# A change to a kernel

A Trainium2 kernel in raw Bass for eight cores. Each change is traced through the code before it is run; then its result is given, and at the end why.

## The inputs

From the reference program:

~~~python
D_MODEL = 1024
BATCH = 8
SEQ = 2048
DEPTH = 1
DEC_BATCH = 128
DEC_SEQ = 8
PAST_LEN = 16384
PAGE_SIZE = 128
D_A = D_MODEL
D_B = D_MODEL
K_A = 3
K_B = 31
PLE_DIM = 256
EPS = 1e-6
LN_EPS = 1e-5
SPLITS = [D_A, 2 * D_A, 3 * D_A, 4 * D_A,
          4 * D_A + D_B, 4 * D_A + 2 * D_B, 4 * D_A + 3 * D_B,
          4 * D_A + 3 * D_B + D_MODEL]
D_IN = 4 * D_A + 3 * D_B + 2 * D_MODEL
kernel_name = "hybrid_shortconv_conformer_conv_decoder_step"
def setup_inputs(seed: int = 0) -> dict:
    key = jax.random.key(seed)
    ks = jax.random.split(key, 24)
    f32 = jnp.float32
    def nrm(k, shape, scale):
        return jax.random.normal(k, shape, f32) * scale
    return {
        "x_prompt": nrm(ks[0], (BATCH, SEQ, D_MODEL), 1.0),
        "x_sample": nrm(ks[1], (DEC_BATCH, DEC_SEQ, D_MODEL), 1.0),
        "state_conv_a": nrm(ks[2], (DEPTH, DEC_BATCH, K_A - 1, D_A), 1.0),
        "state_conv_b": nrm(ks[3], (DEPTH, DEC_BATCH, K_B - 1, D_B), 0.5),
        "p_prompt": nrm(ks[4], (DEPTH, BATCH, SEQ, PLE_DIM), 1.0),
        "p_sample": nrm(ks[5], (DEPTH, DEC_BATCH, DEC_SEQ, PLE_DIM), 1.0),
        "g_mix": 1.0 + nrm(ks[6], (DEPTH, D_MODEL), 0.02),
        "w_in": nrm(ks[7], (DEPTH, D_MODEL, D_IN), D_MODEL ** -0.5),
        "w_conv_a": nrm(ks[8], (DEPTH, K_A, D_A), K_A ** -0.5),
        "w_out_a": nrm(ks[9], (DEPTH, D_A, D_MODEL), D_A ** -0.5),
        "w_conv_b": nrm(ks[10], (DEPTH, K_B, D_B), K_B ** -0.5),
        "b_conv_b": nrm(ks[11], (DEPTH, D_B), 0.02),
        "ln_g": 1.0 + nrm(ks[12], (DEPTH, D_B), 0.02),
        "ln_b": nrm(ks[13], (DEPTH, D_B), 0.02),
        "w_out_b": nrm(ks[14], (DEPTH, D_B, D_MODEL), D_B ** -0.5),
        "w_o": nrm(ks[15], (DEPTH, D_MODEL, D_MODEL), D_MODEL ** -0.5),
        "w_pe": nrm(ks[16], (DEPTH, PLE_DIM, D_MODEL), PLE_DIM ** -0.5),
        "g_ple": 1.0 + nrm(ks[17], (DEPTH, D_MODEL), 0.02),
        "w_pg": nrm(ks[18], (DEPTH, D_MODEL, D_MODEL), D_MODEL ** -0.5),
        "g_final": 1.0 + nrm(ks[19], (D_MODEL,), 0.02),
    }
~~~

## The kernel

This version passes the check below. Parts that the changes do not touch are left out, as marked.

~~~python
import contextlib
import itertools
import numpy as np
import concourse.bass as bass
import concourse.mybir as mybir
from concourse.bass_utils import run_bass_kernel_spmd
F32 = mybir.dt.float32
BF16 = mybir.dt.bfloat16
AF = mybir.ActivationFunctionType
ALU = mybir.AluOpType
D = 1024
NCH = 8
KB = 31
EPS = 1e-6
LN_EPS = 1e-5
NTOK = 2176
V_GMIX, V_GPLE, V_BCONV, V_LNG, V_LNB = 0, 8, 16, 24, 32
V_WCA = 40
NV = 64
NPH = 8
NBL = 256
NQ = 8
NLAG = 5
NWIN = 336
CHUNKS = [(0, 512), (512, 512), (1024, 512), (1536, 512), (2048, 128)]
class Sched:
    def __init__(self, nc):
        self.nc = nc
        self.ops = []
        self.last_writer = {}
        self.readers = {}
        self.chan_count = {}
        self.inherit = {}
    def alias(self, new, old):
        got = set()
        for r in old:
            w = self.last_writer.get(r)
            if w is not None:
                got.add(w)
            got.update(self.readers.get(r, {}).values())
            got |= self.inherit.get(r, set())
        for r in new:
            self.inherit[r] = self.inherit.get(r, set()) | got
    def add(self, eng, fn, reads=(), writes=(), dma=None):
        idx = len(self.ops)
        chan = eng if dma is None else ("dma", dma)
        deps = set()
        raw = set()
        for r in reads:
            w = self.last_writer.get(r)
            if w is not None:
                deps.add(w)
                raw.add(w)
        for r in writes:
            deps |= self.inherit.pop(r, set())
            w = self.last_writer.get(r)
            if w is not None:
                deps.add(w)
            for rd in self.readers.get(r, {}).values():
                deps.add(rd)
        keep = set()
        for d in deps:
            o = self.ops[d]
            if o["chan"] == eng and dma is None:
                if eng == "pe":
                    continue
            keep.add(d)
        for r in reads:
            self.readers.setdefault(r, {})[chan] = idx
        for r in writes:
            self.last_writer[r] = idx
            self.readers[r] = {}
        seq = None
        if dma is not None:
            seq = self.chan_count.get(chan, 0) + 1
            self.chan_count[chan] = seq
        self.ops.append(dict(eng=eng, chan=chan, fn=fn, deps=keep, dma=dma, seq=seq,
                             signal=dma is not None))
        for d in keep:
            self.ops[d]["signal"] = True
        return idx
    def emit(self, final_wait_eng="sp"):
        nc = self.nc
        ops = self.ops
        cnt = {}
        for o in ops:
            if o["dma"] is None and o["signal"]:
                cnt[o["chan"]] = cnt.get(o["chan"], 0) + 1
                o["seq"] = cnt[o["chan"]]
        chans = []
        for o in ops:
            if o["signal"] and o["chan"] not in chans:
                chans.append(o["chan"])
        with contextlib.ExitStack() as st:
            sems = {}
            for c in chans:
                nm = "s_" + (c if isinstance(c, str) else "d_" + str(c[1]))
                sems[c] = st.enter_context(nc.semaphore(nm))
            block = st.enter_context(nc.Block())
            final = {}
            for o in ops:
                if o["dma"] is not None:
                    final[o["chan"]] = o["seq"] * 16
            def run(engname, e):
                waited = {}
                for o in ops:
                    if o["eng"] != engname:
                        continue
                    need = {}
                    for d in o["deps"]:
                        od = ops[d]
                        v = od["seq"] * (16 if od["dma"] is not None else 1)
                        if v > need.get(od["chan"], 0):
                            need[od["chan"]] = v
                    for c, v in need.items():
                        if waited.get(c, 0) >= v:
                            continue
                        e.wait_ge(sems[c], v)
                        waited[c] = v
                    ins = o["fn"](e)
                    if o["signal"]:
                        ins.then_inc(sems[o["chan"]], 16 if o["dma"] is not None else 1)
                if engname == final_wait_eng:
                    for c, v in final.items():
                        if waited.get(c, 0) < v:
                            e.wait_ge(sems[c], v)
            @block.tensor
            def _(e):
                run("pe", e)
            @block.scalar
            def _(e):
                run("act", e)
            @block.vector
            def _(e):
                run("dve", e)
            @block.gpsimd
            def _(e):
                run("pool", e)
            @block.sync
            def _(e):
                run("sp", e)
def build_program():
    nc = bass.Bass("TRN2", target_bir_lowering=False)
    def din(name, shape):
        return nc.dram_tensor(name, shape, F32, kind="ExternalInput").ap()
    def dout(name, shape):
        return nc.dram_tensor(name, shape, F32, kind="ExternalOutput").ap()
# ... lines 148 to 163 left out
    y_d = dout("y", [NTOK, D])
# ... lines 165 to 169 left out
    vd = [nc.dram_tensor(f"vd{j}", [128, 2048], BF16, kind="Internal").ap() for j in range(NCH)]
    vsd = [nc.dram_tensor(f"vsd{j}", [128, 128], BF16, kind="Internal").ap() for j in range(NCH)]
    csd = [nc.dram_tensor(f"csd{j}", [128, 128], F32, kind="Internal").ap() for j in range(NCH)]
    with contextlib.ExitStack() as st:
        BASE = 16512
        SIZE = 229344 - BASE
        st.enter_context(nc.sbuf_tensor("arena", [128, SIZE - 64], mybir.dt.uint8))
        size_of = {F32: 4, BF16: 2}
        def at(name, shape, dt, off):
            n = size_of[dt]
            for s in shape[1:]:
                n *= s
            assert off % 32 == 0 and off + n <= SIZE - 64, (name, off, n)
            return nc.alloc_sbuf_tensor_at("t_" + name, shape, dt, offset=BASE + off)
        cur = [0]
        def take(n):
            o = cur[0]
            cur[0] += (n + 31) // 32 * 32
            return o
        def sb(name, shape, dt):
            n = size_of[dt]
            for s in shape[1:]:
                n *= s
            return at(name, shape, dt, take(n))
# ... lines 194 to 202 left out
        mhalf = sb("mhalf", [128, 1], F32)
# ... lines 204 to 206 left out
        ssq = sb("ssq", [128, 64], F32)
        msq = sb("msq", [128, 64], F32)
        rsd = sb("rsd", [128, 64], F32)
# ... lines 210 to 218 left out
        NRING = 8
        o_ring = cur[0]
        ring = [sb(f"ring{i}", [128, NCH, 128], BF16) for i in range(NRING)]
        NTMP = 8
# ... lines 223 to 225 left out
        NVST = 4
# ... lines 227 to 229 left out
        NWP = 3
# ... lines 231 to 235 left out
        EARLY = ["tw"] + [f"vst{i}" for i in range(NVST)] + [f"v80{c}" for c in "zph"] + [f"v80p{q}" for q in range(NQ)]
        MID = EARLY + [f"v81{c}" for c in "zph"] + [f"v81p{q}" for q in range(NQ)] + [f"Wp{i}" for i in range(NWP)]
        LATE = MID + [f"c8{i}" for i in range(NC8)] + [f"c8s{i}" for i in range(2)] + [f"vs8{i}" for i in range(2)]
# ... lines 239 to 244 left out
        SX_RES = [f"sx{si}" for si in range(4)] + ["sxh", "sextsh", "sextsn", "bzh"]
# ... lines 246 to 248 left out
        YA_RES = [f"ya{j}_{si}" for j in range(NCH) for si in range(5)]
        cur[0] = max(cur[0], o_s2end)
        o_r4 = o_cb + 4 * NTOK * 4
        NXS = 6
        xs1 = [at(f"x1{i}", [128, D], F32, o_r4 + 4096 * i) for i in range(NXS)]
        NXB = 4
# ... lines 255 to 257 left out
        A = [at(f"A{i}", [128, D], F32, o) for i, o in enumerate((o_uT[2], o_uT[2] + 4096, o_ya, o_ya + 4096))]
# ... lines 259 to 262 left out
        wpe_t = at("wpe_t", [128, 2, D], BF16, o_X + 8192)
        B = [at(f"B{i}", [128, D], F32, o_ya + 4096 * (2 + i)) for i in range(2)]
        yt = [at(f"yt{i}", [128, D], F32, o_ya + 4096 * (4 + i)) for i in range(2)]
        gfin = at("gfin", [128, D], F32, o_ya + 4096 * 6)
        pT = [at(f"pT{i}", [128, 2, 128], BF16, o) for i, o in enumerate((o_hista, o_hista + 512, o_uT[3] + 6144))]
        ps = st.enter_context(nc.psum_tensor("ps", [128, 8, 512], F32))
        psb = ps.bitcast(BF16)
        S = Sched(nc)
        free_banks = list(range(8))
        def balloc():
            return free_banks.pop(0)
        def bfree(*bs):
            free_banks.extend(bs)
        def two(b0, b1, c0, c1, step=1):
            lo, hi = min(b0, b1), max(b0, b1)
            return ps[:, lo:hi + 1:hi - lo, c0:c1:step]
        def balloc2():
            age, lo = min((max(free_banks.index(b), free_banks.index(b + 1)), b) for b in free_banks if b + 1 in free_banks)
            free_banks.remove(lo)
            free_banks.remove(lo + 1)
            return lo, lo + 1
        tmp_ctr = [0]
        def talloc():
            k = tmp_ctr[0] % NTMP
            tmp_ctr[0] += 1
            return k
        SWQ = 6
        swq_ctr = [0]
        def swq():
            r = f"swq{swq_ctr[0] % SWQ}"
            swq_ctr[0] += 1
            return r
        def pdma(out, in_, reads, writes, key):
            S.add("pool", lambda e: e.dma_start(out=out, in_=in_), reads=reads, writes=list(writes) + [swq()], dma=key)
        def sdma(out, in_, reads, writes, key):
            S.add("sp", lambda e: e.dma_start(out=out, in_=in_), reads=reads, writes=writes, dma=key)
        WL, WG = [], []
        def add_group(srcs):
            WG.append(list(range(len(WL), len(WL) + len(srcs))))
            for sap in srcs:
                WL.append((sap, len(WG) - 1))
        def wcol(c0, j):
            return w_in[8 * c0 + j]
# ... lines 306 to 331 left out
        def pump(maxn=8):
            n = 0
            while n < maxn and ring_free and wnext[0] < len(WL):
                t = wnext[0]
                wnext[0] += 1
                n += 1
                k = ring_free.pop(0)
                slot_of[t] = k
                pdma(ring[k].rearrange("p k m -> p (k m)"), WL[t][0], [], [f"ring{k}"], f"ring{k}")
        def wgroup():
            g = gnext[0]
            gnext[0] += 1
            assert all(t in slot_of for t in WG[g]), "weight tile not prefetched"
            return g, [slot_of[t] for t in WG[g]]
        def wdone(g):
            for t in WG[g]:
                ring_free.append(slot_of[t])
            pump()
        def mm8(b, k_ring, rhs_fn, rhs_res_fn, n):
            for k in range(NCH):
                S.add("pe", lambda e, k=k: e.matmul(ps[:, b, 0:n], lhsT=ring[k_ring][:, k, :], rhs=rhs_fn(k),
                                                    start=(k == 0), stop=(k == NCH - 1)),
                      reads=[f"ring{k_ring}"] + rhs_res_fn(k), writes=[f"ps{b}"])
        def proj(b, k_ring, si, o=0, n=None):
            n = n or CHUNKS[si][1]
            tt = range(4 * si + o // 128, 4 * si + (o + n) // 128)
            res = [f"uT{t}" for t in tt], [f"uT{t}" for t in tt] + [f"uTh{t}" for t in tt]
            mm8(b, k_ring, lambda k: uT[si][:, k, o:o + n], lambda k: res[k // 4], n)
        stat_ctr = [0]
        def rms_stats(src_ap, src_res, junk_ap, junk_res):
            c = stat_ctr[0] % 64
            stat_ctr[0] += 1
            S.add("act", lambda e: e.activation(out=junk_ap, in_=src_ap, func=AF.Square, accum_out=ssq[:, c:c + 1]),
                  reads=src_res, writes=list(junk_res) + [f"ssq{c}"])
            S.add("pool", lambda e: e.tensor_scalar(out=msq[:, c:c + 1], in0=ssq[:, c:c + 1], scalar1=1.0 / D,
                                                    scalar2=EPS, op0=ALU.mult, op1=ALU.add),
                  reads=[f"ssq{c}"], writes=[f"msq{c}"])
            S.add("pool", lambda e: e.tensor_tensor(out=rsd[:, c:c + 1], in0=msq[:, c:c + 1], in1=mhalf[:, 0:1],
                                                    op=ALU.pow),
                  reads=[f"msq{c}", "mhalf"], writes=[f"rsd{c}"])
            return rsd[:, c:c + 1], f"rsd{c}"
        def vcol(off, j):
            return vecs[:, off + j:off + j + 1]
        TILES = [16] + list(range(16))
        xnext = [0]
        def s1_load(i, reads=()):
            assert i == xnext[0]
            xnext[0] += 1
            t = TILES[i]
            sdma(xs1[i % NXS][:], x_d[128 * t:128 * t + 128, :], reads, [f"x1{i % NXS}"], f"x1{i % NXS}")
# ... lines 382 to 389 left out
        def busy(n):
            b = balloc()
            for _ in range(n):
                S.add("pe", lambda e: e.matmul(ps[:, b, :], lhsT=xb1[3][:, 0:128], rhs=xb1[3][:, 0:512], start=True, stop=True),
                      reads=["xb13"], writes=[f"ps{b}"])
            bfree(b)
        busy(16)
        s1st = {}
        def parts(i):
            return [(0, 512), (512, 512)] if i < 3 else [(0, D)]
        def s1_a1(i):
            if i < len(TILES):
                xq, bq = i % NXS, i % NXB
                s1st[i] = rms_stats(xs1[xq][:], [f"x1{xq}"], xb1[bq][:], [f"xb1{bq}", f"xb1h{bq}"])
        def s1_a2(i):
            if i >= len(TILES):
                return
            xq, bq = i % NXS, i % NXB
            rs_ap, rs_res = s1st[i]
            for c, w in parts(i):
                S.add("act", lambda e, c=c, w=w: e.activation(out=xb1[bq][:, c:c + w], in_=xs1[xq][:, c:c + w], func=AF.Copy,
                                                              scale=rs_ap),
                      reads=[f"x1{xq}", rs_res], writes=[f"xb1{bq}" if c == 0 else f"xb1h{bq}"])
            while NXS <= xnext[0] <= i + NXS and xnext[0] < len(TILES):
                s1_load(xnext[0])
# ... lines 415 to 436 left out
        def vsd_store(j):
            pdma(vsd[j], vkeep_s[:, j, :], [f"vkeep_s{j}"], [f"vsd{j}"], f"vsd{j % 4}")
# ... lines 439 to 475 left out
        def hist_load(j):
            s = j % 2
            pdma(v8[s][:, :, 260:340], h8_d[j], [], [f"v8{s}h"], f"v8{s}h")
        def conv_load(j):
            s = j % 2
            if j >= 2:
                hist_load(j)
            if j < 7:
                sdma(v8[s][:, :, 4:260], vd[j].rearrange("c (a m) -> (c a) m", m=NBL).rearrange("(q r) m -> r q m", r=128),
                     [f"vd{j}_{si}" for si in range(4)], [f"v8{s}p"], f"v8{s}p")
            else:
                for q in range(NQ):
                    sdma(v8[s][:, q, 4:260], vrow[16 * q:16 * q + 16, :].rearrange("c (a m) -> c a m", m=NBL),
                         [f"vst{i}" for i in range(NVST)], [f"v8{s}p"] if q == 0 else [f"v8{s}p{q}"], f"v8{s}p{q}")
        def vs_load(j):
            s = j % 2
            sdma(vs8[s][:], vsd[j].rearrange("c (a m) -> (c a) m", m=16).rearrange("(q r) m -> r q m", r=128),
                 [f"vsd{j}"], [f"vs8{s}"], f"vs8{s}")
        def conv_samples(j):
            s = j % 2
            S.add("dve", lambda e: e.tensor_copy(out=v8[s][:, :, 264:340:5], in_=vs8[s][:]),
                  reads=[f"vs8{s}"], writes=[f"v8{s}h"])
            if j + 2 < NCH:
                vs_pend.append(j + 2)
        def w_build(j, hh):
            w = (2 * j + hh) % NWP
            c0 = (j * NQ + 4 * hh) * NLAG
            S.add("dve", lambda e: e.tensor_tensor(
                out=Wp[w].rearrange("p a (c b) -> p a c b", b=NPH),
                in0=mask.rearrange("p (c b) -> p c b", b=NPH).unsqueeze(1).to_broadcast([128, 4 * NLAG, 16, NPH]),
                in1=tw[:, c0:c0 + 4 * NLAG, :].unsqueeze(2).to_broadcast([128, 4 * NLAG, 16, NPH]), op=ALU.mult),
                reads=["tw", "mask"], writes=[f"Wp{w}"])
# ... lines 508 to 537 left out
        def w_next(k):
            if NWP <= k < 2 * NCH:
                w_build(k // 2, k % 2)
        def conv_back(j):
            sdma(cb[:, j, 2048:NTOK], csd[j], [f"csd{j}"], [f"c{j}_4"], f"cbs{j % 2}")
        def crow(j, si):
            return [f"c{j}_4"] if si == 4 else [f"cq{j}_{q}" for q in range(NQ)]
        def acc_s(j):
            for a, b, sis in ((0, 1024, (0, 1)), (1024, NTOK, (2, 3, 4))):
                if j == 0:
                    S.add("dve", lambda e, a=a, b=b: e.tensor_scalar(
                        out=accs[:, a:b], in0=cb[:, j, a:b], scalar1=vcol(V_BCONV, j), scalar2=None, op0=ALU.add),
                        reads=sum((crow(j, si) for si in sis), ["vecs"]), writes=[f"accs{si}" for si in sis])
                else:
                    S.add("dve", lambda e, a=a, b=b: e.scalar_tensor_tensor(
                        out=accs[:, a:b], in0=cb[:, j, a:b], scalar=vcol(V_BCONV, j), in1=accs[:, a:b],
                        op0=ALU.add, op1=ALU.add),
                        reads=sum((crow(j, si) for si in sis), ["vecs"]) + [f"accs{si}" for si in sis],
                        writes=[f"accs{si}" for si in sis])
# ... lines 557 to 570 left out
        def acc(j):
            acc_s(j)
            acc_q(j)
# ... lines 574 to 625 left out
        def s3_job(j, si):
# ... lines 627 to 646 left out
            if si == 3:
                S.add("pool", lambda e: e.tensor_copy(out=sx[:, 0:2, 1:NBL], in_=sx[:, 8:10, 0:NBL - 1]),
                      reads=["sx3"], writes=["sxh"])
                S.add("pool", lambda e: e.tensor_copy(out=skeep[:, j, :].unsqueeze(2), in_=sx[:, 8:10, NBL - 1:NBL]),
                      reads=["sx3"], writes=[f"skeep{j}"])
            if si == 4:
                S.add("pool", lambda e: e.tensor_copy(out=skeep_s[:, j, :], in_=sexts[:, 128:160]),
                      reads=["sextsn"], writes=[f"skeep_s{j}"])
            tz = talloc()
            S.add("act", lambda e: e.activation(out=tmp[tz][:, 0:n], in_=ps[:, bz, 0:n], func=AF.Silu),
                  reads=[f"ps{bz}"], writes=[f"tmp{tz}"])
            if si == 3:
                zap, zres = bzh[:, 0:n], "bzh"
            else:
                zap, zres = tmp[tz][:, 0:n], f"tmp{tz}"
            S.add("dve", lambda e: e.tensor_tensor(out=zap, in0=ps[:, bb, 0:n], in1=tmp[tz][:, 0:n], op=ALU.mult),
                  reads=[f"ps{bb}", f"tmp{tz}"], writes=[zres])
            bfree(bh, bc, bz, bb)
            if si != 3:
                taps(j, si, zap, zres)
# ... lines 667 to 669 left out
        def s4_pre(j, si):
            off, n = CHUNKS[si]
            tx = talloc()
            S.add("dve", lambda e: e.scalar_tensor_tensor(
                out=tmp[tx][:, 0:n], in0=cb[:, j, off:off + n], scalar=vcol(V_BCONV, j), in1=accq[:, off:off + n],
                op0=ALU.add, op1=ALU.mult),
                reads=crow(j, si) + [f"cr{j}_{si}", f"accq{si}", "vecs"], writes=[f"tmp{tx}"])
            S.add("dve", lambda e: e.tensor_tensor(
# ... lines 678 to 683 left out
        def s4_job(j, si):
            off, n = CHUNKS[si]
            if j not in s4w:
                s4w[j] = wgroup()
            g, (kz,) = s4w[j]
            pz = balloc()
            proj(pz, kz, si)
            if si == 4:
                wdone(g)
            tx, tb = s4x[j, si], talloc()
            S.add("act", lambda e: e.activation(out=tmp[tb][:, 0:n], in_=ps[:, pz, 0:n], func=AF.Silu),
                  reads=[f"ps{pz}"], writes=[f"tmp{tb}"])
            S.add("dve", lambda e: e.tensor_tensor(
                out=cbb[:, j, 2 * off:2 * off + n], in0=tmp[tx][:, 0:n], in1=tmp[tb][:, 0:n], op=ALU.mult),
                reads=[f"tmp{tx}", f"tmp{tb}"], writes=[f"yb{j}_{si}", f"cr{j}_{si}"])
            bfree(pz)
        s5w = {}
        def s5_job(j, si):
            off, n = CHUNKS[si]
            if j not in s5w:
                s5w[j] = wgroup()
            g, (kga, kgb, ka, kbb) = s5w[j]
            pga, pgb, pya, pyb = [balloc() for _ in range(4)]
            proj(pga, kga, si)
            proj(pgb, kgb, si)
            mm8(pya, ka, lambda k: yaT[:, k, off:off + n], lambda k: [f"ya{k}_{si}"], n)
            mm8(pyb, kbb, lambda k: cbb[:, k, 2 * off:2 * off + n], lambda k: [f"yb{k}_{si}"], n)
            if si == 4:
                wdone(g)
            ta, tb = talloc(), talloc()
            for p, t in ((pga, ta), (pgb, tb)):
                S.add("act", lambda e, p=p, t=t: e.activation(out=tmp[t][:, 0:n], in_=ps[:, p, 0:n], func=AF.Sigmoid),
                      reads=[f"ps{p}"], writes=[f"tmp{t}"])
            for p, t in ((pya, ta), (pyb, tb)):
                S.add("dve", lambda e, p=p, t=t: e.tensor_tensor(out=tmp[t][:, 0:n], in0=ps[:, p, 0:n],
                                                                 in1=tmp[t][:, 0:n], op=ALU.mult),
                      reads=[f"ps{p}", f"tmp{t}"], writes=[f"tmp{t}"])
            S.add("dve", lambda e: e.tensor_tensor(
                out=cbb[:, j, 2 * off + n:2 * off + 2 * n], in0=tmp[ta][:, 0:n], in1=tmp[tb][:, 0:n], op=ALU.add),
                reads=[f"tmp{ta}", f"tmp{tb}", f"cr{j}_{si}"], writes=[f"m{j}_{si}"])
            bfree(pga, pgb, pya, pyb)
        s6 = {}
        def s6_x(t):
            q = t % 3
            sdma(xs[q][:], x_d[128 * t:128 * t + 128, :], [], [f"xs{q}"], f"xs{q}")
        def s6_p(t):
            pdma(pT[t % 3][:], pT_d[:, :, 128 * t:128 * t + 128], [], [f"pT{t % 3}"], f"pT{t % 3}")
        def s6_A(t):
            si = 4 if t == 16 else t // 4
            o, n = CHUNKS[si]
            mcol = 2 * o + n + 128 * t - o
            q, x, w = t % 3, t % 2, t % 4
            b0, b1 = balloc2()
            for h, b in enumerate((b0, b1)):
                for k in range(NCH):
                    S.add("pe", lambda e, h=h, b=b, k=k: e.matmul(
                        ps[:, b, :], lhsT=cbb[:, k, mcol:mcol + 128], rhs=wo_t[:, k, 512 * h:512 * h + 512],
                        start=(k == 0), stop=(k == NCH - 1)),
                        reads=[f"m{k}_{si}", f"wo{k // 4}"], writes=[f"ps{b}"])
            S.add("dve", lambda e: e.tensor_tensor(
                out=A[w].rearrange("p (h d) -> p h d", h=2), in0=two(b0, b1, 0, 512),
                in1=xs[q].rearrange("p (h d) -> p h d", h=2), op=ALU.add),
                reads=[f"ps{b0}", f"ps{b1}", f"xs{q}"], writes=[f"A{w}"])
            bfree(b0, b1)
            S.add("dve", lambda e: e.tensor_tensor(out=xb[x][:], in0=A[w][:], in1=gple[:], op=ALU.mult),
                  reads=[f"A{w}", "gple"], writes=[f"xb{x}"])
            S.add("sp", lambda e: e.dma_start_transpose(out=u2T[q][:], in_=xb[x][:]),
                  reads=[f"xb{x}"], writes=[f"u2T{q}"], dma=f"u2T{q}")
            s6[t] = rms_stats(A[w][:], [f"A{w}"], xs[q][:], [f"xs{q}"])
        def s6_Cpe(t):
            x = t % 2
            g0, g1 = balloc2()
            e0, e1 = balloc2()
            for h, b in enumerate((g0, g1)):
                for k in range(NCH):
                    S.add("pe", lambda e, h=h, b=b, k=k: e.matmul(
                        ps[:, b, :], lhsT=u2T[t % 3][:, k, :], rhs=wpg_t[:, k, 512 * h:512 * h + 512],
                        start=(k == 0), stop=(k == NCH - 1)),
                        reads=[f"u2T{t % 3}", f"wpg{k // 4}"], writes=[f"ps{b}"])
            for h, b in enumerate((e0, e1)):
                for k in range(2):
                    S.add("pe", lambda e, h=h, b=b, k=k: e.matmul(
                        ps[:, b, :], lhsT=pT[t % 3][:, k, :], rhs=wpe_t[:, k, 512 * h:512 * h + 512],
                        start=(k == 0), stop=(k == 1)),
                        reads=[f"pT{t % 3}", "wpe"], writes=[f"ps{b}"])
            rs_ap, rs_res = s6[t]
            S.add("act", lambda e: e.activation(out=B[x].rearrange("p (h d) -> p h d", h=2), in_=two(g0, g1, 0, 512),
                                                func=AF.Sigmoid, scale=rs_ap),
                  reads=[f"ps{g0}", f"ps{g1}", rs_res], writes=[f"B{x}"])
            bfree(g0, g1)
            return e0, e1
        def s6_Cend(t, eb):
            e0, e1 = eb
            x, w = t % 2, t % 4
            bv = B[x].rearrange("p (h d) -> p h d", h=2)
            S.add("dve", lambda e: e.tensor_tensor(out=bv, in0=two(e0, e1, 0, 512), in1=bv, op=ALU.mult),
                  reads=[f"ps{e0}", f"ps{e1}", f"B{x}"], writes=[f"B{x}"])
            bfree(e0, e1)
            S.add("dve", lambda e: e.tensor_tensor(out=B[x][:], in0=B[x][:], in1=A[w][:], op=ALU.add),
                  reads=[f"B{x}", f"A{w}"], writes=[f"B{x}"])
        def s6_sum(t):
            x = t % 2
            s6["y", t] = rms_stats(B[x][:], [f"B{x}"], yt[x][:], [f"yt{x}"])
        def s6_out(t):
            x = t % 2
            rs_ap, rs_res = s6["y", t]
            S.add("dve", lambda e: e.scalar_tensor_tensor(out=yt[x][:], in0=B[x][:], scalar=rs_ap, in1=gfin[:],
                                                          op0=ALU.mult, op1=ALU.mult),
                  reads=[f"B{x}", rs_res, "gfin"], writes=[f"yt{x}"])
            sdma(y_d[128 * t:128 * t + 128, :], yt[x][:], [f"yt{x}"], [], f"yt{x}")
        def s6_last(t):
            x, w = t % 2, t % 4
            parts = [(0, 512), (512, 256), (768, 256)]
            ebs = balloc2()
            rs_ap, rs_res = s6[t]
            for h, b in enumerate(ebs):
                for k in range(2):
                    S.add("pe", lambda e, h=h, b=b, k=k: e.matmul(
                        ps[:, b, :], lhsT=pT[t % 3][:, k, :], rhs=wpe_t[:, k, 512 * h:512 * h + 512],
                        start=(k == 0), stop=(k == 1)),
                        reads=[f"pT{t % 3}", "wpe"], writes=[f"ps{b}"])
            gbs = [balloc() for _ in parts]
            for (o, n), b in zip(parts, gbs):
                for k in range(NCH):
                    S.add("pe", lambda e, o=o, n=n, b=b, k=k: e.matmul(
                        ps[:, b, 0:n], lhsT=u2T[t % 3][:, k, :], rhs=wpg_t[:, k, o:o + n],
                        start=(k == 0), stop=(k == NCH - 1)),
                        reads=[f"u2T{t % 3}", f"wpg{k // 4}"], writes=[f"ps{b}"])
            c = stat_ctr[0] % 64
            stat_ctr[0] += len(parts)
            def sig(i):
                (o, n), b = parts[i], gbs[i]
                S.add("act", lambda e: e.activation(out=B[x][:, o:o + n], in_=ps[:, b, 0:n], func=AF.Sigmoid, scale=rs_ap),
                      reads=[f"ps{b}", rs_res], writes=[f"B{x}h{i}"])
            def comb(i):
                (o, n), b = parts[i], ebs[parts[i][0] // 512]
                S.add("dve", lambda e: e.tensor_tensor(out=B[x][:, o:o + n], in0=ps[:, b, o % 512:o % 512 + n],
                                                       in1=B[x][:, o:o + n], op=ALU.mult),
                      reads=[f"ps{b}", f"B{x}h{i}"], writes=[f"B{x}h{i}"])
                S.add("dve", lambda e: e.tensor_tensor(out=B[x][:, o:o + n], in0=B[x][:, o:o + n], in1=A[w][:, o:o + n],
                                                       op=ALU.add),
                      reads=[f"B{x}h{i}", f"A{w}"], writes=[f"B{x}h{i}"])
            def sqr(i):
                o, n = parts[i]
                S.add("act", lambda e: e.activation(out=yt[x][:, o:o + n], in_=B[x][:, o:o + n], func=AF.Square,
                                                    accum_out=ssq[:, c + i:c + i + 1]),
                      reads=[f"B{x}h{i}"], writes=[f"yt{x}h{i}", f"ssq{c + i}"])
                S.add("pool", lambda e: e.tensor_scalar(
                    out=msq[:, c + i:c + i + 1], in0=ssq[:, c + i:c + i + 1], scalar1=1.0 / D,
                    scalar2=EPS if i == 0 else msq[:, c + i - 1:c + i], op0=ALU.mult, op1=ALU.add),
                    reads=[f"ssq{c + i}"] + ([f"msq{c + i - 1}"] if i else []), writes=[f"msq{c + i}"])
            sig(0)
            s6_sum(t - 1)
            comb(0)
            sig(1)
            sig(2)
            sqr(0)
            comb(1)
            comb(2)
            sqr(1)
            sqr(2)
            s6_out(t - 1)
            cl = c + len(parts) - 1
            S.add("pool", lambda e: e.tensor_tensor(out=rsd[:, c:c + 1], in0=msq[:, cl:cl + 1], in1=mhalf[:, 0:1],
                                                    op=ALU.pow),
                  reads=[f"msq{cl}", "mhalf"], writes=[f"rsd{c}"])
            for h in range(2):
                hs = slice(512 * h, 512 * h + 512)
                rr = [f"B{x}h0"] if h == 0 else [f"B{x}h1", f"B{x}h2"]
                yr = [f"yt{x}h0"] if h == 0 else [f"yt{x}h1", f"yt{x}h2"]
                S.add("dve", lambda e, hs=hs: e.scalar_tensor_tensor(
                    out=yt[x][:, hs], in0=B[x][:, hs], scalar=rsd[:, c:c + 1], in1=gfin[:, hs], op0=ALU.mult, op1=ALU.mult),
                    reads=rr + [f"rsd{c}", "gfin"], writes=yr)
                sdma(y_d[128 * t:128 * t + 128, hs], yt[x][:, hs], yr, [], f"yl{h}")
            bfree(*gbs, *ebs)
        s1_a1(0)
        s1_load(2, ["ssq0"])
        pump(2)
        s1_a2(0)
        s1_b(0)
        busy(10)
        nxt = [7]
        def s1_step():
            i = nxt[0]
            if i < len(TILES):
                nxt[0] += 1
                s1_b(i)
                s1_a2(i + 1)
                s1_a1(i + 2)
        def s1_load5():
            s1_load(5, ["ssq2"])
        def piece(j, i):
            if i == 0:
                s2_proj(j, 4)
            else:
                s2_proj(j, 0, 128 * (i - 1), 128)
        s1_a1(1)
        s1_load(3, ["ssq1"])
        s1_load(4, ["rsd1"])
        pump(2)
        s1_a2(1)
        FIRST = [(0, 0), (s1_b, 1), (busy, 4), (s1_a1, 2), (s1_load5, None), (0, 1), (s1_a2, 2), (1, 0), (1, 1), (s1_b, 2),
                 (busy, 4), (s1_a1, 3), (0, 2), (s1_a2, 3), (1, 2), (2, 0), (s1_b, 3), (s1_a1, 4), (2, 1), (s1_a2, 4),
                 (2, 2), (0, 3), (s1_b, 4), (s1_a1, 5), (1, 3), (s1_a2, 5), (2, 3), (0, 4), (s1_b, 5), (s1_a1, 6), (1, 4),
                 (s1_a2, 6), (2, 4), (3, 0), (s1_b, 6), (s1_a1, 7), (3, 1), (s1_a2, 7), (3, 2), (s1_a1, 8), (3, 3), (3, 4)]
        for f, i in FIRST:
            if f in (0, 1, 2, 3):
                piece(f, i)
            elif i is None:
                f()
            else:
                f(i)
        PIECES = []
        PIECES += [(1, 0, 256, (1, 0, 1, 0)), (1, 256, 256, (1, 1, 1, 0)), (2, 0, 256, (1, 1, 0, 1)),
                   (2, 256, 256, (1, 0, 1, 0)), (3, 0, 512, (0, 0, 0, 0))]
        builds = [(0, 0), (0, 1), (1, 0)]
        for p, (si, o, n, prep) in enumerate(PIECES):
            for j in range(4):
                if si == 3 and 1 <= j < 3:
# ... lines 903 to 913 left out
            if p == 0:
                S.add("pool", lambda e: e.memset(onesf, 1.0), writes=["onesf"])
                S.add("pool", lambda e: e.memset(epsc[:], LN_EPS), writes=["epsc"])
                for i in range(2):
                    S.add("pool", lambda e, i=i: e.memset(v8[i][:, :, 0:4], 0.0), writes=[f"v8{i}z"])
                for j in range(4):
                    vsd_store(j)
                pdma(mask[:], mask_d, [], ["mask"], "mask")
                pdma(tw.rearrange("p a b -> p (a b)"), tw_d, [], ["tw"], "tw")
                sdma(hista[:], sa_d, [], ["hista"], "hista")
        S.alias([f"cq{q}_{g}" for q in range(4, 8) for g in range(NQ)] + [f"c{q}_4" for q in range(4, 8)], X1_RES)
        jobs = [(j, si) for j in range(4, 8) for si in (4, 0, 1, 2, 3)]
        halves = [(j, h) for j in range(NCH) for h in range(2)]
        POS = [2, 3, 4, 5, 6, 7, 8, 9, 11, 13, 16, 18]
# ... lines 928 to 930 left out
        def half():
            k = hk[0]
            j, h = halves[k]
            hk[0] += 1
            conv_half(j, h)
            if h == 0 and j >= 1:
                conv_back(j - 1)
            if h == 1 and j + 2 < NCH:
                pend.append(j + 2)
        def half_end(k):
            w_next(k + NWP)
            j, h = halves[k]
            if h == 1 and j >= 2:
                acc_s(j - 2)
            if h == 0 and j >= 3:
                acc_q(j - 3)
        owed = []
        for i, (j, si) in enumerate(jobs):
            for c in range(6):
                if POS[2 * c] - (c > 0) == i:
# ... lines 951 to 961 left out
            while pend and (pend[0] < j or (pend[0] == j and si == 3)):
                conv_load(pend.pop(0))
            if i == len(jobs) - 3:
                conv_samples(6)
        while owed:
            half_end(owed.pop(0))
        for _ in range(2):
            half()
            half_end(hk[0] - 1)
        S.alias(SX_RES, EARLY)
        S.add("pool", lambda e: e.memset(sx[:, 0:2, 0:1], 0.0), writes=["sxh"])
        conv_samples(7)
        s3_job(0, 3)
        for _ in range(2):
            half()
            half_end(hk[0] - 1)
        S.alias([f"ya{j}_{si}" for j in range(5) for si in range(5)], MID)
        S.alias([f"ya{j}_{si}" for j in range(5, 8) for si in range(5)], LATE)
        s3_job(0, 0)
        conv_back(7)
# ... lines 982 to 994 left out
        s3_job(1, 4)
        sdma(ncbp_d, vkeep.rearrange("p a b -> p (a b)"), [f"vkeep{j}" for j in range(NCH)], [], "o_ncbp")
        sdma(ncbs_new_d, vkeep_s.rearrange("p a b -> p (a b)"), [f"vkeep_s{j}" for j in range(NCH)], ["vkdone"], "o_ncbs")
        todo = weave[10:]
        for i, (kind, j, si) in enumerate(todo):
            if kind == "a":
                for nx in itertools.takewhile(lambda w: w[0] == "b", todo[i + 1:]):
                    s4_pre(*nx[1:])
                s3_job(j, si)
            else:
                s4_job(j, si)
        sdma(ncap_d, skeep.rearrange("p a b -> p (a b)"), [f"skeep{j}" for j in range(NCH)], [], "o_ncap")
        sdma(ncas_d, skeep_s.rearrange("p a b -> p (a b)"), [f"skeep_s{j}" for j in range(NCH)], [], "o_ncas")
        sdma(ncbs_hist_d, sbh_d, [], [], "o_hist")
        ACC = [f"acc{c}{si}" for c in "sq" for si in range(5)]
        S.alias(["wo0", "wo1"], ACC)
        S.alias(["wpe", "xs0", "xs1"], SX_RES)
        S.alias(["pT0", "pT1"], ["hista"])
        for j in range(NCH - 1):
            for si in range(5):
# ... lines 1015 to 1017 left out
            if j == 2:
                pdma(wpe_t[:], w_pe, [], ["wpe"], "wpe")
            if j == 5:
                s6_x(0)
                s6_x(1)
                s6_p(0)
                s6_p(1)
        j = NCH - 1
        s5_job(j, 0)
        s5_job(j, 1)
        S.alias(["wpg0", "wpg1"], [f"uT{t}" for t in range(8)])
        for h in range(2):
            pdma(wpg_t[:, 4 * h:4 * h + 4, :], w_pg[:, 4 * h:4 * h + 4, :], [], [f"wpg{h}"], f"wpg{h}")
        assert {0, 1, 3, 4} <= set(ring_free)
        S.alias(["gple"], ["ring0", "ring1"])
        S.alias(["xb0"], ["ring3"])
        S.alias(["xb1"], ["ring4"])
        S.alias(["u2T0", "u2T1"], ["vkdone"] + [f"vkeep_s{i}" for i in range(NCH)])
        sdma(gple[:], gple_d, [], ["gple"], "gple")
        s5_job(j, 2)
        S.alias(["A0", "A1"], [f"uT{t}" for t in range(8, 12)])
        s6_A(0)
        s5_job(j, 3)
        S.alias(["u2T2", "xs2", "pT2"], [f"uT{t}" for t in range(12, 16)])
        s6_x(2)
        s6_p(2)
        s6_A(1)
        s5_job(j, 4)
        S.alias(["A2", "A3", "B0", "B1", "yt0", "yt1", "gfin"], YA_RES)
        sdma(gfin[:], gfin_d, [], ["gfin"], "gfin")
        s6_x(3)
        s6_A(2)
        s6_x(4)
        NT = NTOK // 128
        for t in range(NT - 1):
            eb = s6_Cpe(t)
            if t + 3 < NT:
                s6_p(t + 3)
            s6_Cend(t, eb)
            if t < NT - 2:
                s6_sum(t)
            if t + 5 < NT:
                s6_x(t + 5)
            if t + 3 < NT:
                s6_A(t + 3)
            if t < NT - 2:
                s6_out(t)
        x = (NT - 1) % 2
        S.alias([f"B{x}h{i}" for i in range(3)], [f"B{x}"])
        S.alias([f"yt{x}h{i}" for i in range(3)], [f"yt{x}"])
        s6_last(NT - 1)
        S.emit()
    return nc
_CACHE = {}
def kernel(x_prompt, x_sample, state_conv_a, state_conv_b, p_prompt, p_sample,
           g_mix, w_in, w_conv_a, w_out_a, w_conv_b, b_conv_b, ln_g, ln_b,
           w_out_b, w_o, w_pe, g_ple, w_pg, g_final):
    f = lambda a: np.ascontiguousarray(np.asarray(a, dtype=np.float32))
    NC = 8
    def fm(v):
        return f(v).reshape(8, 128).T
    vecs = np.zeros((128, NV), np.float32)
    vecs[:, V_GMIX:V_GMIX + 8] = fm(g_mix[0])
    vecs[:, V_GPLE:V_GPLE + 8] = fm(g_ple[0])
    vecs[:, V_BCONV:V_BCONV + 8] = fm(b_conv_b[0])
    vecs[:, V_LNG:V_LNG + 8] = fm(ln_g[0])
    vecs[:, V_LNB:V_LNB + 8] = fm(ln_b[0])
    vecs[:, V_WCA:V_WCA + 24] = f(w_conv_a[0]).reshape(3, 8, 128).transpose(2, 1, 0).reshape(128, 24)
    bylag = np.zeros((D, 7 + 40), np.float32)
    bylag[:, 7:7 + KB] = f(w_conv_b[0])[::-1].T
    tw = np.zeros((NCH * NQ, 16, NPH, NLAG * NPH), np.float32)
    for a in range(NPH):
        tw[:, :, a, :] = bylag[:, 7 - a:47 - a].reshape(NCH * NQ, 16, NLAG * NPH)
    tw = f(tw.reshape(NCH * NQ, 128, NLAG * NPH).transpose(1, 0, 2).reshape(128, -1))
    mask = f(np.repeat(np.repeat(np.eye(16, dtype=np.float32), NPH, axis=0), NPH, axis=1))
    gple = np.ascontiguousarray(np.broadcast_to(f(g_ple[0])[None, :], (128, D)))
    gfin = np.ascontiguousarray(np.broadcast_to(f(g_final)[None, :], (128, D)))
    vecs = f(np.concatenate([vecs, np.eye(128, dtype=np.float32)], axis=1))
    def cols(w):
        n = w.shape[1] // 128
        return f(f(w).reshape(8, 128, n, 128).transpose(2, 1, 0, 3).reshape(n, 128, D))
    def rows(w):
        return f(f(w).reshape(-1, 128, D).transpose(1, 0, 2))
    shared = dict(w_in=cols(w_in[0]), w_oa=cols(w_out_a[0]), w_ob=cols(w_out_b[0]), w_o=rows(w_o[0]),
                  w_pg=rows(w_pg[0]), w_pe=rows(w_pe[0]), tw=tw, mask=mask, vecs=vecs, gfin=gfin, gple=gple)
    def phases(a):
        return f(a).reshape(NBL, NPH, -1).transpose(1, 0, 2).reshape(NPH * NBL, -1)
# ... lines 1105 to 1108 left out
    for c in range(NC):
# ... lines 1110 to 1114 left out
        p = np.concatenate([phases(p_prompt[c]), ps_], axis=0)
        m["pT"] = f(p.reshape(NTOK, 2, 128).transpose(2, 1, 0))
        m["sa"] = f(sa[s0:s0 + 16].transpose(2, 1, 0).reshape(8, 128, 32).transpose(1, 0, 2))
        hist = np.zeros((16, 40, D), np.float32)
# ... lines 1119 to 1122 left out
        in_maps.append(m)
    if "nc" not in _CACHE:
        _CACHE["nc"] = build_program()
    res = run_bass_kernel_spmd(_CACHE["nc"], in_maps, core_ids=list(range(NC)))
    R = res.results
    def unphase(y):
        return y.reshape(NPH, NBL, D).transpose(1, 0, 2).reshape(NPH * NBL, D)
# ... lines 1130 to 1144 left out
~~~

## The check

Each version is built for the chip and then run in the instruction-level simulator with its race detector on. The run must end, and the outputs must be finite and agree with the reference within bounds. A version can fail by a data race, a semaphore race, a deadlock, NaN or inf, wrong values, a read of memory that it has not written, or a refusal by the build. The simulator fills memory that was never written with NaN and refuses most reads of bytes that still belong to an earlier tile.

## Change 1, to the kernel above

~~~diff
--- before.py
+++ after.py
@@ -791,71 +791,92 @@
                                                           op0=ALU.mult, op1=ALU.mult),
                   reads=[f"B{x}", rs_res, "gfin"], writes=[f"yt{x}"])
             sdma(y_d[128 * t:128 * t + 128, :], yt[x][:], [f"yt{x}"], [], f"yt{x}")
-        def s6_last(t):
-            x, w = t % 2, t % 4
-            parts = [(0, 512), (512, 256), (768, 256)]
-            ebs = balloc2()
-            rs_ap, rs_res = s6[t]
-            for h, b in enumerate(ebs):
-                for k in range(2):
-                    S.add("pe", lambda e, h=h, b=b, k=k: e.matmul(
-                        ps[:, b, :], lhsT=pT[t % 3][:, k, :], rhs=wpe_t[:, k, 512 * h:512 * h + 512],
-                        start=(k == 0), stop=(k == 1)),
-                        reads=[f"pT{t % 3}", "wpe"], writes=[f"ps{b}"])
-            gbs = [balloc() for _ in parts]
-            for (o, n), b in zip(parts, gbs):
+        def s6_tail(t):
+            ta, tb = t - 1, t
+            parts = {ta: [(0, 512), (512, 512)], tb: [(0, 512), (512, 256), (768, 256)]}
+            gb, eb, cc = {}, {}, {}
+            def gates(t, i):
+                o, n = parts[t][i]
+                b = gb[t, i] = balloc()
                 for k in range(NCH):
-                    S.add("pe", lambda e, o=o, n=n, b=b, k=k: e.matmul(
+                    S.add("pe", lambda e, k=k: e.matmul(
                         ps[:, b, 0:n], lhsT=u2T[t % 3][:, k, :], rhs=wpg_t[:, k, o:o + n],
                         start=(k == 0), stop=(k == NCH - 1)),
                         reads=[f"u2T{t % 3}", f"wpg{k // 4}"], writes=[f"ps{b}"])
-            c = stat_ctr[0] % 64
-            stat_ctr[0] += len(parts)
-            def sig(i):
-                (o, n), b = parts[i], gbs[i]
+            def emb(t):
+                for h in range(2):
+                    b = eb[t, h] = balloc()
+                    for k in range(2):
+                        S.add("pe", lambda e, h=h, b=b, k=k: e.matmul(
+                            ps[:, b, :], lhsT=pT[t % 3][:, k, :], rhs=wpe_t[:, k, 512 * h:512 * h + 512],
+                            start=(k == 0), stop=(k == 1)),
+                            reads=[f"pT{t % 3}", "wpe"], writes=[f"ps{b}"])
+            def sig(t, i):
+                (o, n), b, x = parts[t][i], gb[t, i], t % 2
+                rs_ap, rs_res = s6[t]
                 S.add("act", lambda e: e.activation(out=B[x][:, o:o + n], in_=ps[:, b, 0:n], func=AF.Sigmoid, scale=rs_ap),
                       reads=[f"ps{b}", rs_res], writes=[f"B{x}h{i}"])
-            def comb(i):
-                (o, n), b = parts[i], ebs[parts[i][0] // 512]
+            def comb(t, i):
+                (o, n), b, x, w = parts[t][i], eb[t, parts[t][i][0] // 512], t % 2, t % 4
                 S.add("dve", lambda e: e.tensor_tensor(out=B[x][:, o:o + n], in0=ps[:, b, o % 512:o % 512 + n],
                                                        in1=B[x][:, o:o + n], op=ALU.mult),
                       reads=[f"ps{b}", f"B{x}h{i}"], writes=[f"B{x}h{i}"])
                 S.add("dve", lambda e: e.tensor_tensor(out=B[x][:, o:o + n], in0=B[x][:, o:o + n], in1=A[w][:, o:o + n],
                                                        op=ALU.add),
                       reads=[f"B{x}h{i}", f"A{w}"], writes=[f"B{x}h{i}"])
-            def sqr(i):
-                o, n = parts[i]
+            def sqr(t, i):
+                (o, n), x = parts[t][i], t % 2
+                if t not in cc:
+                    cc[t] = stat_ctr[0] % 64
+                    stat_ctr[0] += 3
+                c, last = cc[t] + i, i == len(parts[t]) - 1
                 S.add("act", lambda e: e.activation(out=yt[x][:, o:o + n], in_=B[x][:, o:o + n], func=AF.Square,
-                                                    accum_out=ssq[:, c + i:c + i + 1]),
-                      reads=[f"B{x}h{i}"], writes=[f"yt{x}h{i}", f"ssq{c + i}"])
+                                                    accum_out=ssq[:, c:c + 1]),
+                      reads=[f"B{x}h{i}"], writes=[f"yt{x}h{i}", f"ssq{c}"])
                 S.add("pool", lambda e: e.tensor_scalar(
-                    out=msq[:, c + i:c + i + 1], in0=ssq[:, c + i:c + i + 1], scalar1=1.0 / D,
-                    scalar2=EPS if i == 0 else msq[:, c + i - 1:c + i], op0=ALU.mult, op1=ALU.add),
-                    reads=[f"ssq{c + i}"] + ([f"msq{c + i - 1}"] if i else []), writes=[f"msq{c + i}"])
-            sig(0)
-            s6_sum(t - 1)
-            comb(0)
-            sig(1)
-            sig(2)
-            sqr(0)
-            comb(1)
-            comb(2)
-            sqr(1)
-            sqr(2)
-            s6_out(t - 1)
-            cl = c + len(parts) - 1
-            S.add("pool", lambda e: e.tensor_tensor(out=rsd[:, c:c + 1], in0=msq[:, cl:cl + 1], in1=mhalf[:, 0:1],
-                                                    op=ALU.pow),
-                  reads=[f"msq{cl}", "mhalf"], writes=[f"rsd{c}"])
-            for h in range(2):
-                hs = slice(512 * h, 512 * h + 512)
-                rr = [f"B{x}h0"] if h == 0 else [f"B{x}h1", f"B{x}h2"]
-                yr = [f"yt{x}h0"] if h == 0 else [f"yt{x}h1", f"yt{x}h2"]
-                S.add("dve", lambda e, hs=hs: e.scalar_tensor_tensor(
-                    out=yt[x][:, hs], in0=B[x][:, hs], scalar=rsd[:, c:c + 1], in1=gfin[:, hs], op0=ALU.mult, op1=ALU.mult),
-                    reads=rr + [f"rsd{c}", "gfin"], writes=yr)
-                sdma(y_d[128 * t:128 * t + 128, hs], yt[x][:, hs], yr, [], f"yl{h}")
-            bfree(*gbs, *ebs)
+                    out=msq[:, c:c + 1], in0=ssq[:, c:c + 1], scalar1=1.0 / D,
+                    scalar2=EPS if i == 0 else msq[:, c - 1:c], op0=ALU.mult, op1=ALU.add),
+                    reads=[f"ssq{c}"] + ([f"msq{c - 1}"] if i else []), writes=[f"msq{c}"])
+                if last:
+                    S.add("pool", lambda e: e.tensor_tensor(out=rsd[:, c:c + 1], in0=msq[:, c:c + 1], in1=mhalf[:, 0:1],
+                                                            op=ALU.pow),
+                          reads=[f"msq{c}", "mhalf"], writes=[f"rsd{c}"])
+            def out(t):
+                x, c = t % 2, cc[t] + len(parts[t]) - 1
+                for h in range(2):
+                    hs = slice(512 * h, 512 * h + 512)
+                    ii = [i for i, (o, n) in enumerate(parts[t]) if o // 512 == h]
+                    S.add("dve", lambda e, hs=hs: e.scalar_tensor_tensor(
+                        out=yt[x][:, hs], in0=B[x][:, hs], scalar=rsd[:, c:c + 1], in1=gfin[:, hs],
+                        op0=ALU.mult, op1=ALU.mult),
+                        reads=[f"B{x}h{i}" for i in ii] + [f"rsd{c}", "gfin"], writes=[f"yt{x}h{i}" for i in ii])
+                    sdma(y_d[128 * t:128 * t + 128, hs], yt[x][:, hs], [f"yt{x}h{i}" for i in ii], [], f"yl{t % 2}{h}")
+            gates(ta, 0)
+            gates(ta, 1)
+            emb(ta)
+            emb(tb)
+            for i in range(3):
+                gates(tb, i)
+            sig(ta, 0)
+            sig(ta, 1)
+            s6_sum(ta - 1)
+            comb(ta, 0)
+            comb(ta, 1)
+            s6_out(ta - 1)
+            sqr(ta, 0)
+            sqr(ta, 1)
+            sig(tb, 0)
+            sig(tb, 1)
+            comb(tb, 0)
+            sig(tb, 2)
+            sqr(tb, 0)
+            comb(tb, 1)
+            comb(tb, 2)
+            sqr(tb, 1)
+            sqr(tb, 2)
+            out(ta)
+            out(tb)
+            bfree(*gb.values(), *eb.values())
         s1_a1(0)
         s1_load(2, ["ssq0"])
         pump(2)
@@ -1049,23 +1070,23 @@
         s6_A(2)
         s6_x(4)
         NT = NTOK // 128
-        for t in range(NT - 1):
+        for t in range(NT - 2):
             eb = s6_Cpe(t)
             if t + 3 < NT:
                 s6_p(t + 3)
             s6_Cend(t, eb)
-            if t < NT - 2:
+            if t < NT - 3:
                 s6_sum(t)
             if t + 5 < NT:
                 s6_x(t + 5)
             if t + 3 < NT:
                 s6_A(t + 3)
-            if t < NT - 2:
+            if t < NT - 3:
                 s6_out(t)
-        x = (NT - 1) % 2
-        S.alias([f"B{x}h{i}" for i in range(3)], [f"B{x}"])
-        S.alias([f"yt{x}h{i}" for i in range(3)], [f"yt{x}"])
-        s6_last(NT - 1)
+        for x in range(2):
+            S.alias([f"B{x}h{i}" for i in range(3)], [f"B{x}"])
+            S.alias([f"yt{x}h{i}" for i in range(3)], [f"yt{x}"])
+        s6_tail(NT - 1)
         S.emit()
     return nc
 _CACHE = {}
~~~

### Trace

1. The hunks in order.
 - Hunk 1 replaces `s6_last(t)` with `s6_tail(t)`, which handles `ta = t - 1` and `tb = t`. It touches PSUM banks through `balloc`, `B[x]`, `yt[x]`, `A[w]`, `u2T`, `pT`, columns of `ssq`/`msq`/`rsd`, and store channels `yl{t % 2}{h}`.
 - Inside it, `gates` takes one bank per part, `emb` takes two banks per tile, and `sig`, `comb`, `sqr` and `out` follow. One `bfree(*gb.values(), *eb.values())` stands at the end.
 - Hunk 2 shortens the loop to `range(NT - 2)` and moves the `s6_sum`/`s6_out` guards to `t < NT - 3`. It aliases `B{x}h{i}` and `yt{x}h{i}` for both x, then calls `s6_tail(NT - 1)`.

2. Tile coverage. `NT = 2176 // 128 = 17`.
 - The loop runs t = 0..14. `s6_Cpe` and `s6_Cend` cover 0..14, while `s6_sum` and `s6_out` cover 0..13.
 - At t = 0, `s6_p(3)`, `s6_x(5)` and `s6_A(3)` are issued. At t = 11, `s6_x(16)` comes from `t + 5 < 17`. At t = 13, `s6_p(16)` and `s6_A(16)` come from `t + 3 < 17`. At t = 14 neither runs.
 - So `s6[15]`, `s6[16]`, `u2T[0]` and `u2T[1]` are set before the tail (15 % 3 = 0, 16 % 3 = 1). `pT[0]` and `pT[1]` were loaded at t = 12 and t = 13.
 - The tail has ta = 15 and tb = 16, and calls `s6_sum(14)` and `s6_out(14)`. No tile is dropped.

3. Operands of the tail. `B[1]`/`yt[1]` serve tile 15, and `B[0]`/`yt[0]` serve tile 16. The A slots are 15 % 4 = 3 and 16 % 4 = 0; `A[0]` was written by `s6_A(16)` at t = 13, after `s6_Cend(12)` had read it. The matmul outputs are 512 or 256 fp32 columns from offset 0, so each fits one 2 KiB bank. `comb` has one PSUM input, read by the Vector engine. The pool instructions touch SBUF only.

4. Statistics columns. `cc[t]` is `stat_ctr[0] % 64` and the counter advances by 3. Does c + 2 run past column 63?
 - The `rms_stats` calls are 17 for stage 1 if every tile reaches `s1_a1`, then 17 from `s6_A`, and 15 from `s6_sum` (0..14). That gives 49 before `cc[15]`.
 - Tile 15 then takes 49 and 50, and tile 16 takes 52 to 54.
 - Part of the stage-1 driving code is left out, but the total tile count bounds it. The columns stay inside 64.

5. PSUM banks. `free_banks = list(range(8))` gives eight entries, and `balloc` is `return free_banks.pop(0)`. What is free when the tail begins?
 - `s6_A` takes two through `balloc2` and frees both. `s6_Cpe` takes four, frees `g0, g1`, and `s6_Cend` frees `e0, e1`.
 - The last trip, t = 14, calls `s6_Cpe(14)` and `s6_Cend(14)` and no `s6_A`. All of its banks are returned.
 - In the printed jobs, `s5_job` and `s4_job` return what they take, and `s3_job` ends in `bfree(bh, bc, bz, bb)`. At most the eight banks are free.

6. The tail's allocations, by hand:
 - `gates(ta, 0)`: 1 held.
 - `gates(ta, 1)`: 2 held.
 - `emb(ta)`: `b = eb[t, h] = balloc()` for h = 0, 1, so 4 held.
 - `emb(tb)`: 6 held.
 - `for i in range(3): gates(tb, i)`: i = 0 gives 7, i = 1 gives 8, and i = 2 asks for a ninth.

 Is anything returned between? `sig`, `comb`, `sqr` and `out` contain no `bfree`, and none of them has been called yet. `s6_sum(ta - 1)` allocates nothing. The only return is the final `bfree(*gb.values(), *eb.values())`, after every request. The old `s6_last` held 2 + 3 = 5 banks. The new one holds 5 gate banks plus 4 embedding banks, which is 9.

7. What the ninth request does. `balloc` calls `pop(0)` on an empty Python list, with no fallback and no recycling, so it raises an IndexError. This occurs inside `build_program()` while the operation list is being recorded, before `S.emit()` creates any instruction. The Trainium skill's PSUM page gives 8 banks of 2 KiB per partition, so the list matches the memory and the demand really exceeds it. A list longer than eight would need a double free in the lines left out, and the printed lines show none.

8. The aliases, for completeness. They are taken before `s6_tail`. `Sched.alias` snapshots `last_writer` and `readers` at that moment. For `B0` this catches the final add of `s6_Cend(14)`, but `s6_sum(14)` and `s6_out(14)` are recorded later, inside the tail, under the plain names `B0` and `yt0`.
 - `sig(tb, 0)` writes `B[0][:, 0:512]` as `B0h0`. Its waits are the gate bank, `rsd` of tile 16 and the snapshot. Does anything place it after the Vector read of `B[0]` in `s6_out(14)`?
 - The preceding ScalarE instructions `sqr(ta, 0)` and `sqr(ta, 1)` wait for `comb(ta, ·)`, which stand ahead of that read in the Vector stream. No wait reaches the read itself.

9. The same holds for `yt0`. `sqr(tb, 0)` writes `yt[0][:, 0:512]` as `yt0h0`. It waits for `comb(tb, 0)`, which comes after the Vector write of `s6_out(14)`, so that write should be covered. The store of tile 14, `sdma(y_d[...], yt[x][:], [f"yt{x}"], ...)`, reads the buffer on a DMA channel that `sqr(tb, 0)` never waits for. In the old order the matching call was `s6_out(t - 1)` on the other parity, so its snapshot was complete. Here write-after-read orders are missing, which would be a data race if the program got as far as running.

10. The tile 15 side. `B1` was last written by `s6_Cend(13)`, and `s6_sum(13)` and `s6_out(13)` were recorded at t = 13, before the alias. The store of tile 13 is in the readers of `yt1`. `B1h0`, `B1h1`, `yt1h0` and `yt1h1` therefore inherit every earlier user, and this side is ordered.

11. Weighing. Two faults stand: the ninth bank request, and the snapshot taken before `s6_sum(14)`/`s6_out(14)`. The first is met while the program is being built, is independent of any schedule, and prevents the second from ever being simulated. The forecast is that the build stops for want of a PSUM bank at `gates(tb, 2)`.

Verdict before the run: the build refuses it (chance of passing: 2 in 100).

### Result

The version was refused by the build.

~~~text
IndexError: pop from empty list
  line 1089, in build_program: s6_tail(NT - 1)
  line 859, in s6_tail: gates(tb, i)
  line 800, in gates: b = gb[t, i] = balloc()
  line 273, in balloc: return free_banks.pop(0)
~~~

## Trying a fix

Step 6 found it: line 859 is its third gates(tb, i), line 800 its ninth balloc, line 273 the empty pop. The repair returns tile 15's first gate bank after its Sigmoid. Steps 8 and 9 found the early snapshot of B0 and yt0, so those aliases are taken again after s6_out(14).

~~~diff
--- before.py
+++ after.py
@@ -856,7 +856,9 @@
             emb(ta)
             emb(tb)
-            for i in range(3):
+            for i in range(2):
                 gates(tb, i)
             sig(ta, 0)
+            bfree(gb.pop((ta, 0)))
+            gates(tb, 2)
             sig(ta, 1)
             s6_sum(ta - 1)
@@ -864,4 +866,6 @@
             comb(ta, 1)
             s6_out(ta - 1)
+            S.alias([f"B{tb % 2}h{i}" for i in range(3)], [f"B{tb % 2}"])
+            S.alias([f"yt{tb % 2}h{i}" for i in range(3)], [f"yt{tb % 2}"])
             sqr(ta, 0)
             sqr(ta, 1)
~~~

Eight banks are held before sig(ta, 0); one is returned and taken again, and the reader entry of its ps name makes TensorE wait for that Sigmoid. The pop keeps the final bfree from returning it twice. The new aliases give tile 16 waits on both s6_out(14) uses and its store. Every new wait points to an earlier recorded operation, so no cycle arises. A left-out line that keeps a bank is the remaining risk. Chance of passing: 93 in 100.

The patched version passed the check.

The run confirms that the patched version builds and passes in the simulator; it was not run on a chip. The patch cures both faults, but no run tested the alias hunk alone. Its bank hunk adds one order: `gates(tb, 2)` now waits for `sig(ta, 0)`. The earlier aliases for x = 0 remain as a harmless incomplete snapshot, which the later calls complete.

## Why change 1 failed

The rule comes from the code: `balloc` hands out eight banks and has no fallback, so a bank must be returned before a ninth is requested. The removed `s6_last` held 2 + 3 = 5.

`S.alias` copies only the uses recorded before it. The old order recorded all of the last tile's parity before the snapshot, because `s6_sum(t - 1)` and `s6_out(t - 1)` used the other parity.

On a chip. The build refuses this version, so no program exists and nothing reaches a chip.

The trace in hindsight. The forecast before the run was right, and for the right cause. Step 6 decided it by counting the requests with no return between them; step 7 gave the exception and step 5 the eight free entries. Step 5 rested partly on left-out lines, those of `s3_job` and of earlier stages such as `s2_proj` and `conv_half`, and step 7 on no double free in unseen lines. Step 5 is also loose in saying that `s3_job` ends in `bfree(bh, bc, bz, bb)`: the printed lines call `taps(j, si, zap, zres)` after it when `si != 3`. This does not change the count in the tail. The message shows the list empty in the loop `gates(tb, i)` without naming `i`. The patched version holds eight banks before its first return in the tail, and it builds, so the first eight requests succeed and it was the ninth that failed.

The second fault, steps 8 and 9, was never run by itself. By the code, the snapshot for `B0` and `yt0` precedes `s6_sum(14)` and `s6_out(14)`, so a race is likely. The patched version does not have it, because it takes those aliases again after `s6_out(ta - 1)` and before `sig(tb, 0)`.

To carry over. When a change merges two iterations that take PSUM banks from a list, count the banks held at each request, less those already returned. When resources are renamed through a snapshot such as `S.alias`, check that every use under the old name that the new names must follow is recorded before the snapshot, or is ordered in some other way.
